# A change to a kernel

A Trainium2 kernel in raw Bass. Each change is traced through the code before it is run; then its result is given, and at the end why.

## The inputs

From the reference program:

~~~python
D_MODEL = 1024
BATCH = 1
SEQ = 512
DEPTH = 2
GRID_W = 64
CTX_LEN = 256
CHUNK = 128
A_HEADS = 4
A_HEAD_DIM = 128
A_W = A_HEADS * A_HEAD_DIM
B_GROUPS = 4
B_GROUP_DIM = 128
B_W = B_GROUPS * B_GROUP_DIM
AB_IN = 3 * A_W + 2 * B_W
AB_OUT = A_W + B_W
C_HEADS = 16
C_KV_HEADS = 4
C_GROUP = C_HEADS // C_KV_HEADS
C_HEAD_DIM = 64
C_Q_W = C_HEADS * C_HEAD_DIM
C_KV_W = C_KV_HEADS * C_HEAD_DIM
C_IN = 2 * C_Q_W + 2 * C_KV_W
WINDOW = 128
Q_BLOCK = 128
ROPE_BASE = 10000.0
NORM_EPS = 1e-6
NEG_INF = -1e30
N_EVEN = (DEPTH + 1) // 2
N_ODD = DEPTH // 2
DEPTH_2 = 1
N_META = 16
SSD_HEAD_DIM = 64
SSD_INNER = D_MODEL
SSD_HEADS = SSD_INNER // SSD_HEAD_DIM
SSD_GROUPS = 2
SSD_STATE = 128
SSD_CONV = 4
SB_HEAD_DIM = 64
SB_WIDTH = D_MODEL
SB_HEADS = SB_WIDTH // SB_HEAD_DIM
MIX_WIDTH = SSD_INNER + SB_WIDTH
D_FF = 256 * ((8 * D_MODEL // 3 + 255) // 256)
FFN_CONV = 3
EPS = 1e-6
XBC_WIDTH = SSD_INNER + 2 * SSD_GROUPS * SSD_STATE
OFF_Z = 0
OFF_XBC = OFF_Z + SSD_INNER
def setup_inputs(seed=0):
    out = dict(first_inputs(seed))
    for name, value in second_inputs(seed + 1).items():
        if name != "x":
            out[name + "_2"] = value
    return out
def setup_inputs(seed=0):
    import zlib
    import numpy as np
    out = dict(_drawn_inputs(seed))
    spreads = {}
    factors = {'ctx': 2.9,
     'norm_g': 5.743,
     'v_norm_g': 8.0,
     'spatial_b': 8.0,
     'sink_logit': 8.0,
     'ssd_conv_b_2': 6.845,
     'ffn_conv_b_2': 8.0}
    for name, (base, spread) in spreads.items():
        noise = np.random.default_rng([zlib.crc32(name.encode()), seed]).standard_normal(out[name].shape)
        drawn = base * np.exp(spread * noise) if base else spread * noise
        out[name] = __import__('jax').numpy.asarray(drawn.astype(out[name].dtype))
    for name, factor in factors.items():
        out[name] = (out[name] * factor).astype(out[name].dtype)
    return out
~~~

## The kernel

This version passes the check below. Parts that the changes do not touch are left out, as marked.

~~~python
from contextlib import ExitStack
import numpy as np
import concourse.bass as bass
from concourse import mybir
ALU = mybir.AluOpType
ACT = mybir.ActivationFunctionType
AX = mybir.AxisListType
F32 = mybir.dt.float32
F32R = mybir.dt.float32r
P = 128
D = 1024
KC = D // P
S = 512
CTX = 256
META = 16
SX = S + CTX
T2 = META + S
PAD = P - META
TP = PAD + T2
NT = TP // P
# ... lines 21 to 78 left out
def shape_constants():
# ... lines 80 to 84 left out
    before = np.where(r[None, :] < r[:, None], 0.0, NEG)
# ... lines 86 to 100 left out
    first, n = {}, 0
    for name, v in parts.items():
        first[name] = n
        n += v.shape[1]
    return np.ascontiguousarray(np.concatenate(list(parts.values()), 1).astype(np.float32)), first
CONST_FIRST = shape_constants()[1]
def two_blocks(nc, x, c, ctx, c_ctx, norm_g, ada_w, ada_b, w_in_ab, v_norm_g, spatial_w, spatial_b,
               w_out_ab, w_in_c, sink_logit, w_out_c, final_g, meta_tokens_2, mix_pre_g_2, w_in_2,
# ... lines 109 to 112 left out
    with stack:
# ... lines 114 to 133 left out
        before = sb("before", [P, P])
# ... lines 135 to 196 left out
        xn_hi, xn_lo, zs, xbc = plan(("xn_hi", [P, KC, T2], F32R), ("xn_lo", [P, KC, T2], F32R),
                                     ("zs", [P, KC, TP]), ("xbc", [P, XC + 1, TP]))
        ys_hi, ys_lo = plan(("ys_hi", [P, KC, T2], F32R), ("ys_lo", [P, KC, T2], F32R),
                            start=stage0 + 2 * size([P, KC, T2]) + size([P, KC, TP]))
        mixer = stage0 + 4 * size([P, KC, T2]) + size([P, KC, TP])
        assert size([P, XC + 1, TP]) <= 2 * size([P, KC, T2])
# ... lines 203 to 217 left out
        v_sb, sb_relu, sb_neg, sb_sum, sb_wT = plan(
            ("v_sb", [P, 2, NT, P]), ("sb_relu", [P, SB_BUFS, T2]), ("sb_neg", [P, SB_BUFS, T2]),
            ("sb_sum", [P, SB_BUFS, T2]), ("sb_wT", [P, SB_BUFS, NT, P]), start=mixer)
        q_odd, = plan(("q_odd", [P, 2, T2]), start=mixer + sum(
            size(shape) for shape in ([P, 2, NT, P], [P, SB_BUFS, T2], [P, SB_BUFS, T2], [P, SB_BUFS, T2], [P, SB_BUFS, NT, P])))
# ... lines 223 to 237 left out
        gemm_ps = [bank(0, 2), bank(2, 2)]
# ... lines 239 to 241 left out
        names = """vec_in x_in consts_in small_in dft_in vec_turned cols_ready cond_zeros cond_ready cond_wide group_ready x_turned ctx_ready x_ready
            vec2_in ada_rows rows_taken rows_turned ada1_in ada_acc hot_ready ada_summed ada_taken ada_sums mod_ready mod1_ready gate1_ready fill_ready raw0 raw1 split_half split slab_done evac0 evac1 slab_taken
# ... lines 244 to 248 left out
            chunk_e seg_ready seg_e ssd_operands ssd_y ssd_state ssd_used
            z_evac seg_sub z_silu gated gated_sq ysb_sq ysb_last mix_sums mix_scales mix_sqrt mix_rows mix_a mix_b post_scales sb_evac sb_vt sb_v sb_scores sb_in sb_l sb_d sb_wr sb_wt sb_wc sb_o sb_y
# ... lines 251 to 271 left out
        def two(ap):
            return ap.rearrange("p (h n) -> p h n", h=2)
# ... lines 274 to 281 left out
        NORMS = {
            "l0": (0, TILES_XC, 0, sq0, hp0), "l1": (1, TILES_XC, 0, sq1, hp1),
            "sbn": (None, TILES_2, PAD, sq2, hp2),
            "post": (2, TILES_2, PAD, sq2, hp2), "ffn": (3, TILES_2, PAD, sq3, hp3),
            "fin": (4, TILES_2, PAD, sq4, hp4)}
# ... lines 287 to 297 left out
        PRE_ROWS = pair_ps[0][:, PAD:TP]
# ... lines 299 to 318 left out
        SBU = [(0, 0)] + [(par, blk) for blk in range(1, NT) for par in range(2)]
# ... lines 320 to 328 left out
        def sb_out(u):
            m, v = divmod(u, len(SBU))
            return NT * m + (v + 1) // 2
# ... lines 332 to 336 left out
        def sb_norm(i):
            if isinstance(i, int) and i == 0:
                return {6: 0, 15: 1}
            if isinstance(i, int):
                return {}
            return {3: 0, 9: 1, 15: 2}
        def sb_norm_chunk(i, j):
            return j if isinstance(i, int) else 3 * i + (j - 1)
        def gated_rows(k):
            return zs[:, k, PAD:TP]
        MIX_PS = {5: 1, 6: 0, 7: 2, 0: 1, 1: 0, 2: 1, 3: 0, 4: 1}
        def mix_ps(k):
            return (gemm_ps + pair_ps[1:])[MIX_PS[k]]
# ... lines 350 to 371 left out
        def sb_live(i, u):
            return u < SBN and not (u < 0 and isinstance(i, int) and i == 0)
        def sb_wait(eng, what, per, i, n):
            if not isinstance(i, int) or per * i + n > 0:
# ... lines 376 to 382 left out
        def _(sp):
# ... lines 384 to 422 left out
            def stream(name, src, begin=0, end=None, beside=None):
                u = 2 if SLABS[name] % 2 == 0 else 1
                g0 = SLAB0[name]
                def load(i, j):
                    if not (isinstance(i, int) and g0 + j + u * i < 2):
                        sp.wait_ge(s["split"], g0 + j - 1 + u * i)
                    sp.dma_start(raw[:, (g0 + j) % 2, :, :], src(i, j)).then_inc(s_raw[(g0 + j) % 2], 16)
                def step(i):
                    for j in range(u):
                        load(i, j)
                    if beside:
                        beside(i)
                end = SLABS[name] // u if end is None else end
                if end - begin == 1:
                    step(begin)
                    return
                with sp.Fori(begin, end) as i:
                    step(i)
            def plain(w, c0):
                return lambda i, j: cols_of(w)[:, :, bass.ds(i * 2 * P + (j * P + c0), P)]
            def ada_beside(layer, c0, it0, ring, dma_sems):
                w = ada_w[layer].rearrange("(h k p) n -> p h k n", p=P, k=KH)
                def load(i):
                    for h in range(ADA_RING):
                        sp.wait_ge(s["ada_acc"], ADA_RING * it0 + h + 1 + ADA_RING * i)
                        sp.dma_start(ring[:, h, :, :], w[:, h, :, bass.ds(i * ADA_W + c0, ADA_W)])\
                          .then_inc(dma_sems[h], 16)
                return load
            stream("uv", plain(w_in_ab, 0), 0, 1)
            sp.wait_ge(s["mod_ready"], 1)
            stream("uv", plain(w_in_ab, 0), 1, 3, ada_beside(0, 2 * D - ADA_W, -1, ada_ring, s_ada_in))
            stream("uv", plain(w_in_ab, 0), 3, 4, ada_beside(1, -3 * ADA_W, -1, ada_ring, s_ada_in))
            stream("ga", plain(w_in_ab, 1024), beside=ada_beside(1, ADA_W, 3, ada_ring, s_ada_in))
            stream("xb", plain(w_in_ab, 1536), beside=ada_beside(1, 3 * ADA_W, 5, ada_ring, s_ada_in))
            stream("gb", plain(w_in_ab, 2048))
            sp.wait_ge(s["ada_summed"], 1)
            f = CONST_FIRST["dft_ch"]
            sp.dma_start(dft_ch[:, :], consts[:, f:f + 2 * P]).then_inc(s["dft_in"], 16)
            f = CONST_FIRST["dft_seq"]
            sp.dma_start(dft_seq[:, :, :, :].rearrange("p a b n -> p (a b n)"),
                         consts[:, f:f + 2 * S * S // P]).then_inc(s["dft_in"], 16)
            sp.wait_ge(s["ada_sums"], 1)
# ... lines 465 to 476 stand in the diff
            stream("kv", plain(w_in_c, 1024))
            stream("gc", plain(w_in_c, 1536))
            stream("wo_c", plain(w_out_c, 0))
            stream("dt", lambda i, j: cols_of(w_in_2)[:, :, OFF_DT:OFF_DT + P])
            stream("xbc", plain(w_in_2, OFF_XBC))
            stream("z", plain(w_in_2, 0))
            g0 = SLAB0["sb"]
            with sp.Fori(0, 4) as i:
                for j in range(6):
                    sp.wait_ge(s["split"], g0 + j - 1 + 6 * i)
                    c0 = (OFF_Q, OFF_K, OFF_V)[j % 3] + (j // 3) * P
                    sp.dma_start(raw[:, (g0 + j) % 2, :, :], cols_of(w_in_2)[:, :, bass.ds(i * 2 * P + c0, P)])\
                      .then_inc(s_raw[(g0 + j) % 2], 16)
            wo2 = w_out_2.rearrange("(h k p) n -> p h k n", h=2, p=P)
            g0 = SLAB0["wo_2"]
            for j, (h, k) in enumerate(MIX_SLABS):
                sp.wait_ge(s["split"], g0 + j - 1)
                sp.dma_start(raw[:, (g0 + j) % 2, :, :], wo2[:, h, :, k * P:(k + 1) * P])\
                  .then_inc(s_raw[(g0 + j) % 2], 16)
            g0 = SLAB0["up"]
            with sp.Fori(0, FC) as i:
                for h in range(2):
                    sp.wait_ge(s["split"], g0 + h - 1 + 2 * i)
                    sp.dma_start(raw[:, (g0 + h) % 2, :, :], cols_of(w_up_2)[:, :, bass.ds(i * P + h * FF, P)])\
# ... lines 501 to 503 left out
            with sp.Fori(0, KC // 2) as i:
                for j in range(2 * len(DOWN)):
                    k0, n = DOWN[j % len(DOWN)]
                    sp.wait_ge(s["split"], g0 + j - 1 + 2 * len(DOWN) * i)
                    sp.dma_start(raw[:, (g0 + j) % 2, 0:n, :],
                                 wd[:, k0:k0 + n, bass.ds(i * 2 * P + j // len(DOWN) * P, P)])\
# ... lines 510 to 515 left out
        def _(pool):
# ... lines 517 to 529 left out
            def slab(i, j, before_it):
                pool.wait_ge(s_raw[j], 16 * i + 16)
                if before_it:
                    pool.wait_ge(s["slab_done"], 2 * i + j - 1)
                split(j)
            def slab_pairs(begin, end):
                with pool.Fori(begin, end) as i:
# ... lines 537 to 551 left out
            for r, copy in ((at_or_after, masks[:, 0, :]), (at_or_before, masks[:, 1, :]), (ident, ident_r[:, :])):
                staged(nc.gpsimd.tensor_scalar(copy, r[:, :], 1.0, 0.0, ALU.mult, ALU.add))
# ... lines 554 to 572 left out
            def gate(k):
                staged(nc.gpsimd.tensor_tensor(gated_rows(k), gated_rows(k), xbc[:, k, PAD:TP], ALU.mult))
# ... lines 575 to 584 left out
            def ysb_square(m):
                pool.wait_ge(s["sb_y"], NT * (m + 1) + 1)
                gather_square(m, ysb[:, m, :], mix_sq[:, 1, :], s["ysb_sq"])
            for g in range(-2, 24):
                slab((g0 + 3 + g) // 2, (g0 + 3 + g) % 2, True)
                if g == 0:
                    pool.wait_ge(s["ssd_used"], NT + 1)
# ... lines 592 to 605 left out
        def _(act):
# ... lines 607 to 626 left out
            def block_squares(name, i, parts, gemm_name=None):
                k0, _, _, sq, _ = NORMS[name]
                for j in range(2):
# ... lines 630 to 634 left out
                    for src, c0, n in parts(bass.ds(2 * i + j, 1)):
                        ins = nc.scalar.activation(sq[:, j:j + 1, c0:c0 + n], src, ACT.Square)
                    ins.then_inc(s["sq"], 1)
            def stream_squares(name, gemm_name, parts):
                with act.Fori(0, KC // 2) as i:
                    block_squares(name, i, parts, gemm_name)
                norm_std(name)
            def norm_hi(name):
                _, _, _, _, hp = NORMS[name]
                hi, _, c = OPERAND[name]
                for k in range(KC):
                    act.wait_ge(s["hp"], HP0[name] + k + 1)
                    for _, c0, n, _, shift in norm_sources(name, k):
                        if shift is None:
                            ins = nc.scalar.copy(hi[:, c + k, c0:c0 + n], hp[:, k % 3, c0:c0 + n])
# ... lines 650 to 653 left out
            def evacuate(name, dst, src, func, squares=None, late=0):
                n, b0 = SLABS[name] // PER[name], BLOCK0[name]
                u = 2 if n % 2 == 0 else 1
                if n == 1:
                    act.wait_ge(s["slab_done"], block_done(name, 1))
                    nc.scalar.activation(dst(0), src(gemm_ps[b0 % 2]), func).then_inc(s_evac[b0 % 2], 1)
                    return
                with act.Fori(0, n // u) as i:
                    for j in range(u):
                        act.wait_ge(s["slab_done"], block_done(name, j + 1) + (late if j == 0 else 0) + u * PER[name] * i)
                        nc.scalar.activation(dst(i * u + j), src(gemm_ps[(b0 + j) % 2]), func)\
# ... lines 665 to 676 left out
            act.sem_inc(s["z_evac"], 1)
# ... lines 678 to 683 left out
            nc.scalar.copy(cond_w[:, :, 0:2], cond[:, :, :]).then_inc(s["cond_wide"], 1)
            def take_rows(j):
                act.wait_ge(s["ada_rows"], j + 1)
                nc.scalar.copy(m_rows[:, j * 4 * P:(j + 1) * 4 * P], ada_rows_at(j)).then_inc(s["rows_taken"], 1)
            nc.scalar.preload_act_table_set("sqrt_and_others")
            take_rows(0)
            for k in range(0, KC, 2):
                act.wait_ge(s["x_turned"], KC + k // 2 + 1)
                nc.scalar.copy(ctxT[:, k:k + 2, :].rearrange("p k n -> p (k n)"), bank(k // 2 % 4))\
# ... lines 693 to 702 left out
            def zdst(b0):
                return lambda b: zT[:, bass.ds(b + b0, 1), :]
# ... lines 705 to 711 left out
            for g in range(4):
# ... lines 713 to 715 left out
                nc.scalar.copy(pq[:, :, :], ps[:, 4 * 512:7 * 512].rearrange("p (t n) -> p t n", t=SX // P))\
# ... lines 717 to 720 left out
            for k in range(KC):
                if k == 0:
                    act.wait_ge(s["slab_done"], SLAB0["wo_ab"])
# ... lines 724 to 727 left out
                nc.scalar.copy(op_hi[:, k, :], y0_chunk(k)).then_inc(s["op_hi"], 1)
# ... lines 729 to 732 left out
            evacuate("q", lambda b: q_t[:, bass.ds(b, 1), :], narrow, ACT.Copy)
            evacuate("kv", lambda b: kv_t[:, bass.ds(b, 1), :], wide, ACT.Copy)
            evacuate("gc", lambda b: g_t[:, bass.ds(b, 1), :], narrow, ACT.Silu)
            def sink_column(par, head):
                nc.scalar.copy(att_scores(par, 0)[:, 0:1], sink_raw[:, head:head + 1]).then_inc(s["sink_col"], 1)
# ... lines 738 to 751 left out
            def copy_turned(u):
                act.wait_ge(s["att_out"], NS + u + 1 - PT_BUFS)
                act.wait_ge(s["p_turned"], u + 1)
                nc.scalar.copy(pT[:, u % PT_BUFS, 0:S], bank(0)).then_inc(s["p_copied"], 1)
            def gated_hi(k):
                act.wait_ge(s["att_gate"], PER_PAIR * (k + 1))
                nc.scalar.copy(op_hi[:, k, 0:S], g_t[:, k, :]).then_inc(s["op_hi"], 1)
# ... lines 759 to 786 left out
            nc.scalar.copy(xn_hi[:, :, 0:META], meta_n[:, :, :]).then_inc(s["meta_hi"], 1)
            for k in range(KC):
                act.wait_ge(s["hp"], HP0["pre"] + k + 1)
                nc.scalar.copy(xn_hi[:, k, META:T2], hp2[:, k % 3, META:T2]).then_inc(s["op_hi"], 1)
            def halves(ps_):
                return seg2(ps_)
            def conv_silu(b, j):
                act.wait_ge(s["conv_in"], b + 1)
                nc.scalar.activation(xbc[:, bass.ds(b, 1), PAD:TP], conv[:, j:j + 1, :], ACT.Silu)\
                  .then_inc(s["conv_done"], 1)
            g0, b0 = SLAB0["xbc"], BLOCK0["xbc"]
            def xbc_pair(i, silu):
                for j in range(2):
                    act.wait_ge(s["slab_done"], g0 + j + 1 + 2 * i)
                    nc.scalar.copy(two(xbc[:, bass.ds(2 * i + j, 1), PAD:TP].rearrange("p a n -> p (a n)")),
                                   halves(gemm_ps[(b0 + j) % 2])).then_inc(s_evac[(b0 + j) % 2], 1)
                    if silu:
                        conv_silu(2 * i + j - 2, j)
            evacuate("dt", lambda b: two(xbc[:, XC, PAD:TP]), halves, ACT.Copy)
            nc.scalar.preload_act_table_set("natural_log_exp_and_others")
            act.wait_ge(s["small_in"], SMALL)
            steps(nc.scalar.activation(neg_a[:, :], a_log[:, :], ACT.Exp))
            act.wait_ge(s["dt_e"], 1)
            steps(nc.scalar.activation(dtm[0:16, 2, :], dtm[0:16, 1, :], ACT.Exp))
            steps.wait()
            nc.scalar.activation(dtm[0:16, 1, :], dtm[0:16, 2, :], ACT.Ln, bias=1.0).then_inc(s["dt_l"], 1)
            nc.scalar.preload_act_table_set("silu_and_others")
            xbc_pair(0, False)
            with act.Fori(1, XC // 2) as i:
                xbc_pair(i, True)
# ... lines 817 to 826 stand in the diff
                if kind == 0:
                    for half in range(2):
                        h = slice(HEAD * half, HEAD * half + HEAD)
                        ins = nc.scalar.activation(two(qs[m][h, half, :]), seg2(gemm_ps[0][h, :]), ACT.Copy,
                                                   scale=ATT_SCALE)
                else:
                    ins = nc.scalar.copy(two((ks, vs)[kind - 1][:, m, :]), seg2(gemm_ps[0]))
                ins.then_inc(s["sb_evac"], 1)
            def clear_other(m):
                for half in range(2):
                    h = slice(HEAD * (1 - half), HEAD * (2 - half))
                    nc.scalar.copy(qs[m][h, half, :], zeros[h, 0:1].to_broadcast([HEAD, T2]))
            def chunk_in(i, j):
                act.wait_ge(s["ssd_used"], max(j, 1) + 2 * i)
                back = bass.ds(i * 2 * P + j * P, P)
                nc.scalar.copy(xst[j % 2][:, :, :], xbc[:, 0:XC, back]).then_inc(s["chunk_in"], 1)
                nc.scalar.copy(dt_t[0:16, :], xbc[0:16, XC, back]).then_inc(s["chunk_in"], 1)
            def chunk(i, j, more):
                for g in range(2):
                    act.wait_ge(s["chunk_acs"], 2 * j + g + 1 + 4 * i)
                    nc.scalar.activation(cexp[:, 8 * g:8 * g + 8, :].rearrange("p h l -> p (h l)"), bank(2, 2),
# ... lines 848 to 876 stand in the diff
            act.wait_ge(s["ssd_used"], NT + 1)
            clear_other(1)
            def sb_logs(i, u):
                m, par, blk, nq, q0, nk, buf = sb_unit(u)
                neg = sb_neg[0:nq, buf, 0:nk]
                act.wait_ge(s["sb_in"], SBN * i + u + 1)
                nc.scalar.activation(neg, neg, ACT.Exp).then_inc(s["sb_l"], 1)
                act.wait_ge(s["sb_l"], 2 * SBN * i + 2 * u + 1)
                nc.scalar.activation(neg, neg, ACT.Ln, bias=1.0).then_inc(s["sb_l"], 1)
            def sb_iteration(i, last):
                for u in range(sb_steps(last)):
                    if sb_live(i, u - 2):
                        m, par, blk, nq, q0, nk, buf = sb_unit(u - 2)
                        w_ps, a = sb_bank(u - 2), sb_tile(u - 2, 1)
                        sb_wait(act, "sb_o", 2 * NT, i, sb_out(u - 2 - SB_BUFS) + 1)
                        act.wait_ge(s["sb_wt"], SBN * i + u - 1)
                        ins = nc.scalar.copy(sb_wT[0:META, buf, 0, 0:nq], w_ps[0:META, 0:nq])
                        if blk:
                            ins = nc.scalar.copy(sb_wT[:, buf, 1:1 + blk, :].rearrange("p a n -> p (a n)"),
# ... lines 896 to 901 left out
                    if u in sb_norm(i):
# ... lines 903 to 905 left out
                        nc.scalar.activation(ys_hi[:, bass.ds(sb_norm_chunk(i, j), 1), :],
                                             zs[:, bass.ds(sb_norm_chunk(i, j), 1), PAD:TP], ACT.Identity,
                                             scale=cols[:, 0, bass.ds(sb_norm_chunk(i, j) + COL["ssd_norm"], 1)])\
# ... lines 909 to 914 left out
                    if u in SB_TAKE and (u <= len(SBU) or not last):
                        m, kind, g = SB_TAKE[u]
                        take(m, kind, g0 + 3 + g + 1 + 6 * i)
# ... lines 918 to 920 left out
            def take_mix(k, src):
                nc.scalar.copy(two(mixT[:, k, :]), halves(src)).then_inc(s["mix_a"], 1)
            def take_early(k):
                act.wait_ge(s["slab_done"], g0m + k + 1)
# ... lines 925 to 927 left out
                take_mix(k, gemm_ps[0])
            sb_logs(0, 0)
            sb_iteration(0, False)
            with act.Fori(1, SB_PAIRS // 2 - 1) as i:
# ... lines 932 to 934 left out
            act.wait_ge(s["sb_y"], SB_PAIRS * NT + 1)
# ... lines 936 to 941 left out
            for n, k in enumerate(MIX_ORDER):
                if k >= MIX_EARLY:
                    act.wait_ge(s["slab_done"], g0m + KC + n + 1)
# ... lines 945 to 951 left out
            nc.scalar.activation(stat[:, 0:NT], mix_n[:, 30:35], ACT.Sqrt).then_inc(s["std"], 1)
# ... lines 953 to 959 left out
            with act.Fori(0, FC) as i:
# ... lines 961 to 963 left out
                nc.scalar.copy(f_hi[:, bass.ds(i, 1), :], fgl[:, :].unsqueeze(1)).then_inc(s["ffn_hi"], 1)
            evacuate("down", lambda b: two(fT[:, bass.ds(b, 1), :].rearrange("p a n -> p (a n)")), halves,
                     ACT.Copy, ("fin", fT))
            for t in range(1, S // P, 2):
                act.wait_ge(s["out_turned"], t + 1)
                nc.scalar.copy(y_out[:, t, :], (gemm_ps + pair_ps)[t][:, :]).then_inc(s["out_ready_act"], 1)
        @block.vector
        def _(dve):
# ... lines 972 to 987 left out
            def stream_adds(name):
                clear_sum(name)
                with dve.Fori(0, KC // 2) as i:
# ... lines 991 to 1067 left out
            with dve.Fori(0, ADA_B0) as i:
                steps.begin(i, 2 * KC)
                for h in range(ADA_RING):
                    dve.wait_ge(s_ada_in[h], 16 + 16 * i)
                    ada_products(h, ada_ring[:, h, :, :], lambda c_: ada_acc[:, bass.ds(i, 1), c_, :].rearrange("p a n -> p (a n)"))
# ... lines 1073 to 1097 left out
            def fourier_gate(g):
                dve.wait_ge(s["seq_dft"], g + 1)
                f_ps = gemm_ps[g % 2]
# ... lines 1101 to 1129 left out
            def add_gated(name, layer, with_ctx, norm):
                b0 = BLOCK0[name]
                clear_sum(norm)
                def blocks(i, adds):
                    for j in range(2):
                        dve.wait_ge(s["slab_done"], block_done(name, j + 1) + 2 * i)
                        o = gemm_ps[(b0 + j) % 2]
                        gate = mod[:, bass.ds(2 * i + (24 * layer + 2 * KC + j), 1), :]
                        x_k = xT[:, bass.ds(2 * i + j, 1), META:T2]
                        ins = nc.vector.scalar_tensor_tensor(x_k, o[:, 0:S].unsqueeze(1), gate[:, 0, 0:1], x_k,
                                                             ALU.mult, ALU.add)
                        if with_ctx:
                            c_k = ctxT[:, bass.ds(2 * i + j, 1), :]
# ... lines 1143 to 1149 left out
                with dve.Fori(1, KC // 2) as i:
# ... lines 1151 to 1165 left out
            with dve.Fori(0, KC) as i:
                steps.begin(i, 5)
                q_k = q_t[:, bass.ds(i, 1), :]
# ... lines 1169 to 1257 left out
            for k in range(KC):
                b = BLOCK0["wo_c"] + k
                dve.wait_ge(s["slab_done"], block_done("wo_c", k + 1))
                nc.vector.scalar_tensor_tensor(lat(k), gemm_ps[b % 2][:, 0:S], mod[:, 24 + 2 * KC + k, 0:1], lat(k),
# ... lines 1262 to 1304 left out
            steps(nc.vector.memset(xbc[:, :, 0:PAD], 0.0))
            steps(nc.vector.memset(prev[:, :], 0.0))
            all_evacuated(dve, "dt")
            dtr = xbc[0:16, XC, PAD:TP]
# ... lines 1309 to 1321 left out
            with dve.Fori(0, XC // 2) as i:
                steps.begin(i, 2 * (taps - 1))
                for j in range(2):
                    xk = xbc[:, bass.ds(2 * i + j, 1), :]
                    def w_col(k):
                        return cols[:, 1, bass.ds(2 * i + (j + XC * k), 1)]
                    dve.wait_ge(s_evac[(b0 + j) % 2], 2 + (b0 + j) // 2 + i)
                    dve.wait_ge(s["conv_done"], 2 * i + j + 1)
                    steps(nc.vector.tensor_scalar(conv[:, j:j + 1, :], xk[:, :, PAD:TP], w_col(taps - 1),
                                                  cols[:, 1, bass.ds(2 * i + (j + VEC_B["conv_b"]), 1)],
                                                  ALU.mult, ALU.add))
                    for k in range(1, taps):
                        steps.wait()
                        o = conv[:, j:j + 1, k:T2]
                        ins = nc.vector.scalar_tensor_tensor(o, xk[:, :, PAD:TP - k], w_col(taps - 1 - k), o,
# ... lines 1337 to 1344 left out
            dve.sem_inc(s["ssd_used"], 1)
# ... lines 1346 to 1359 left out
            def chunk(i, j, more):
# ... lines 1361 to 1394 left out
                if more:
                    chunk_start(i, j + 1)
                dve.wait_ge(s["ssd_y"], j + 1 + 2 * i)
                ins = nc.vector.tensor_tensor(xbc[:, 0:KC, bass.ds(i * 2 * P + j * P, P)], xst_t[:, 0:KC, :],
                                              pair_ps[0][:, :].rearrange("p (k l) -> p k l", k=KC), ALU.add)
                if not more:
                    ins.then_inc(s["ssd_used"], 1)
# ... lines 1402 to 1407 left out
                nc.vector.tensor_tensor(prev[:, :], prev[:, :], pair_ps[1][:, :], ALU.add).then_inc(s["ssd_used"], 1)
            chunk_start(0, 0)
            with dve.Fori(0, NT // 2) as i:
                steps.begin(i, 2 * 14)
                for j in range(2):
                    chunk(i, j, True)
                steps.end(NT // 2)
            chunk(NT // 2, 0, False)
            dve.wait_ge(s["ssd_used"], NT + 1)
# ... lines 1417 to 1428 left out
            def sb_iteration(i, last):
                for u in range(sb_steps(last)):
                    if u - 1 in sb_norm(i):
                        j = sb_norm(i)[u - 1]
                        if not isinstance(i, int) or j:
# ... lines 1434 to 1437 left out
                        nc.vector.scalar_tensor_tensor(ys_lo[:, bass.ds(sb_norm_chunk(i, j), 1), :],
                                                       zs[:, bass.ds(sb_norm_chunk(i, j), 1), PAD:TP],
                                                       cols[:, 0, bass.ds(sb_norm_chunk(i, j) + COL["ssd_norm"], 1)],
                                                       ys_hi[:, bass.ds(sb_norm_chunk(i, j), 1), :].bitcast(F32),
                                                       ALU.mult, ALU.subtract)\
                          .then_inc(s["op_ready"], 1)
                    if sb_live(i, u - SB_SKEW) and sb_outputs(u - SB_SKEW):
# ... lines 1445 to 1447 left out
                        dve.wait_ge(s["sb_o"], 2 * NT * i + h + 1)
                        o = sb_bank(u - SB_SKEW)[:, 0:n].unsqueeze(1)
                        nc.vector.tensor_copy(ysb[:, bass.ds(2 * i + m, 1), q0:q0 + n], o).then_inc(s["sb_y"], 1)
# ... lines 1451 to 1461 left out
                    if u % len(SBU) == 1 and u < SBN:
                        m = u // len(SBU)
                        dve.wait_ge(s["sb_vt"], 2 * i + m + 1)
                        steps(nc.vector.tensor_copy(v_sb[0:META, m, 0, :], gemm_ps[0][0:META, 0:P]))
                        steps(nc.vector.tensor_copy(v_sb[:, m, 1:NT, :].rearrange("p t n -> p (t n)"),
                                                    gemm_ps[0][:, P:NT * P]))
# ... lines 1468 to 1473 left out
            with dve.Fori(1, SB_PAIRS // 2 - 1) as i:
# ... lines 1475 to 1487 left out
            dve.wait_ge(s["slab_done"], SLAB0["wo_2"])
# ... lines 1489 to 1511 left out
            for n, k in enumerate(MIX_ORDER):
                if k < MIX_EARLY:
                    dve.wait_ge(s["slab_done"], SLAB0["wo_2"] + KC + n + 1)
                    nc.vector.tensor_tensor(two(mixT[:, k, :]), two(mixT[:, k, :]), seg2(mix_ps(k)), ALU.add)\
# ... lines 1516 to 1518 left out
            nc.vector.scalar_tensor_tensor(mix_n[:, 30:35], pair_ps[1][:, 0:NT], 1.0 / D, mix_n[:, 15:20],
# ... lines 1520 to 1527 left out
            with dve.Fori(0, FC) as i:
                steps.begin(i, 4)
                def w_col(k):
                    return cols[:, 2, bass.ds(i + FC * k, 1)]
                dve.wait_ge(s["slab_done"], g0 + 1 + 2 * i)
                steps.wait()
                nc.vector.tensor_tensor(two(gp[:, 2:2 + T2]), seg2(gemm_ps[b0 % 2]), two(rstd_ffn[:, :]), ALU.mult)\
                  .then_inc(s_evac[b0 % 2], 1)
                dve.wait_ge(s_evac[b0 % 2], 2 + b0 // 2 + i)
                steps(nc.vector.tensor_scalar(gacc[:, :], gp[:, 2:2 + T2], w_col(2),
                                              cols[:, 1, bass.ds(i + VEC_B["ffn_b"], 1)], ALU.mult, ALU.add))
# ... lines 1539 to 1547 left out
                dve.wait_ge(s["slab_done"], g0 + 2 + 2 * i)
                nc.vector.tensor_tensor(two(fgl[:, :]), seg2(gemm_ps[(b0 + 1) % 2]), two(gacc[:, :]), ALU.mult)\
# ... lines 1550 to 1553 left out
                steps(nc.vector.tensor_tensor(f_lo[:, bass.ds(i, 1), :], fgl[:, :].unsqueeze(1),
                                              f_hi[:, bass.ds(i, 1), :].bitcast(F32), ALU.subtract))
# ... lines 1556 to 1561 left out
            for t in range(0, S // P, 2):
                dve.wait_ge(s["out_turned"], t + 1)
                nc.vector.tensor_copy(y_out[:, t, :], (gemm_ps + pair_ps)[t][:, :]).then_inc(s["out_ready"], 1)
        @block.tensor
        def _(pe):
# ... lines 1567 to 1584 left out
            def products(o, hi, lo, w_h, w_l, kn, k0, segs, first, last, slab_end=True, ready=None, rest=None):
                for k in range(kn):
# ... lines 1587 to 1590 left out
                    a, z = first and k == 0, last and k == kn - 1
# ... lines 1592 to 1597 left out
                if slab_end:
                    ins.then_inc(s["slab_done"], 1)
            def gemm(name, hi, lo, segs, ready=None, cuts=((0, KC),), beside=None):
# ... lines 1601 to 1603 left out
                def body(i, ready=None):
                    for jb in range(u):
                        b = b0 + jb
                        pe.wait_ge(s_evac[b % 2], 1 + b // 2 + (i if u == 2 else 0))
                        for h, (k0, kn) in enumerate(cuts):
# ... lines 1609 to 1611 left out
                            products(gemm_ps[b % 2], hi, lo, w_hi[:, slot, :, :], w_lo[:, slot, :, :], kn, k0, segs,
# ... lines 1613 to 1617 left out
                if n > u:
                    with pe.Fori(1, n // u) as i:
# ... lines 1620 to 1713 left out
            for g in range(4):
# ... lines 1715 to 1736 left out
                o = gemm_ps[g % 2]
# ... lines 1738 to 1813 left out
            def values(st, part):
# ... lines 1815 to 1821 left out
                elif att_lasts(2 * st + 2):
# ... lines 1823 to 1851 left out
            ins.then_inc(s["pre_sums"], 1)
            pe.wait_ge(s["pre_scales"], 2)
            for t, (c0, n) in enumerate(TILES_2):
                ins = mm(PRE_ROWS[:, c0:c0 + n], pre_r[0:n, 4 + t:5 + t].to_broadcast([n, P]), ident[0:n, 0:n],
                         start=True, stop=True)
            ins.then_inc(s["pre_rows"], 1)
            for t, (c0, n) in enumerate(TILES_X):
                ins = mm(FINAL_ROWS[:, c0:c0 + n], pre_r[:, t:t + 1].to_broadcast([P, P]), ident[:, :],
                         start=True, stop=True)
            ins.then_inc(s["final_rows"], 1)
            gemm("dt", xn_hi, xn_lo, SEG_2, ready=OP_DONE["y1"])
            gemm("xbc", xn_hi, xn_lo, SEG_2)
            all_evacuated(pe, "xbc")
            def slab_chunk(slot, k):
                products(gemm_ps[0], xn_hi, xn_lo, w_hi[:, slot, k:k + 1, :], w_lo[:, slot, k:k + 1, :], 1, k,
                         SEG_2, k == 0, k == KC - 1, k == KC - 1)
            g0z = SLAB0["z"]
            def z_chunks(t, j, k0, k1):
                for k in range(k0, k1):
                    if k == 0:
# ... lines 1872 to 1886 stand in the diff
                for k in range(KC):
                    nc.tensor.transpose(bank(2, 2)[:, k * P:(k + 1) * P], xst[j % 2][:, k, :], ident[:, :])
                for g in range(2):
                    nc.tensor.transpose(pair_ps[1][:, g * P:(g + 1) * P], xst[j % 2][:, KC + g, :], ident[:, :])
                nc.tensor.transpose(pair_ps[1][:, 2 * P:2 * P + H], dt_t[0:H, :], ident[0:H, 0:H])\
                    .then_inc(s["chunk_turned"], 1)
            def chunk(i, j, more):
                xst_t, xdt_t, t = xst[j % 2], xdt[j % 2], 2 * i + j
                pe.wait_ge(s["chunk_scaled"], j + 1 + 2 * i)
                for g in range(2):
                    if g:
                        pe.wait_ge(s["seg_sub"], 2 * j + 1 + 4 * i)
                    for h in range(8):
                        ins = mm(bank(2, 2)[:, h * P:(h + 1) * P], adt[:, 8 * g + h:8 * g + h + 1].to_broadcast([P, P]),
                                 tri[:, :], start=True, stop=True)
                    ins.then_inc(s["chunk_acs"], 1)
                    if g == 0:
                        pe.wait_ge(s["ssd_used"], j + 1 + 2 * i)
                        mm(pair_ps[1][:, S:S + H], tri[:, :], adt[:, :], start=True, stop=True)
                        mm(pair_ps[1][:, S + H:S + 2 * H], ones[:, :], adt[:, :], start=True, stop=True)
                        for c in range(2):
                            ins = mm(pair_ps[1][:, S + P + c * P:S + 2 * P + c * P], xst_t[:, KC + c, :],
# ... lines 1909 to 1921 stand in the diff
                for h in range(H):
                    o = pair_ps[0][HEAD * (h % 2):HEAD * (h % 2) + HEAD, (h // 2) * P:(h // 2 + 1) * P]
                    mm(o, xdt_t[:, h * HEAD:(h + 1) * HEAD], seg[:, h, :], start=True, stop=False)
                    ins = mm(o, prev[:, h * HEAD:(h + 1) * HEAD], cexp[:, h, :], start=False, stop=True)
                ins.then_inc(s["ssd_y"], 1)
                if not more:
                    return
                pe.wait_ge(s["chunk_b"], j + 2 + 2 * i)
                for g in range(2):
                    ins = mm(pair_ps[1][:, g * S:(g + 1) * S], b_tok[:, j % 2, g * P:(g + 1) * P],
                             xdd[:, g * S:(g + 1) * S], start=True, stop=True)
                ins.then_inc(s["ssd_state"], 1)
            chunk_turn(0, 0)
            with pe.Fori(0, NT // 2) as i:
                for j in range(2):
                    chunk(i, j, True)
            chunk(NT // 2, 0, False)
            g0 = SLAB0["sb"]
            def sb_chunk(i, g, k):
                if k == 0:
                    pe.wait_ge(s["split"], g0 + 3 + g + 1 + 6 * i)
                    if g % 3:
                        pe.wait_ge(s["sb_evac"], 3 + g + 6 * i)
# ... lines 1945 to 1951 stand in the diff
                pe.wait_ge(s["sb_evac"], 3 * m + 2 + 6 * i)
                held = [w + u // SBN * SBN for w in SB_HELD[u % SBN]]
                outputs = [w for w in held if sb_outputs(w)]
                turned = [w for w in held if not sb_outputs(w)]
                if outputs:
                    sb_wait(pe, "sb_y", 2 * NT, i, sb_out(outputs[-1]) + 2)
                if turned:
                    sb_wait(pe, "sb_wc", SBN, i, turned[-1] + 1)
                z_ps = sb_bank(u)
                if blk == 0:
                    pe.sem_inc(s["pe_gate"], 1)
                    for half in range(2):
                        ins = mm(z_ps[32 * half:32 * half + 32, 0:META], qs[m % 2][:, half, 0:32],
                                 ks[:, m % 2, 0:META], start=True, stop=True)
                else:
                    q_u = qs[m % 2][:, par, q0:q0 + nq]
                    if SB_BANKS[u % SBN][1] == 1:
                        ins = mm(z_ps[:, 0:nk], q_u, ks[:, m % 2, 0:nk], start=True, stop=True)
                    else:
                        mm(z_ps[:, S - META:S], q_u, ks[:, m % 2, 0:META], start=True, stop=True)
                        ins = mm(z_ps[:, S:S + blk * P], q_u, ks[:, m % 2, META:nk], start=True, stop=True)
                ins.then_inc(s["sb_scores"], 1)
            g0m = SLAB0["wo_2"]
            def mix_products(n, k0, k1):
                h, k = MIX_SLABS[n]
                o = gemm_ps[0] if n < MIX_EARLY else mix_ps(k)
                if k0 == 0:
                    pe.wait_ge(s["split"], g0m + n + 1)
                hi, lo = ((ys_hi, ys_lo), (xn_hi, xn_lo))[h]
                slot = (g0m + n) % 2
                products(o, hi, lo, w_hi[:, slot, k0:k1, :], w_lo[:, slot, k0:k1, :], k1 - k0, k0, SEG_2,
                         k0 == 0 and (h == 0 or k < MIX_EARLY), k1 == KC and (h == 1 or k < MIX_EARLY), k1 == KC,
                         ready=OP_DONE["ssd"] if n == KC else None)
            def mix_early(c, n):
                for c in range(c, c + n):
                    if c == 0:
                        pe.wait_ge(s["sb_v"], SB_PAIRS)
                        pe.wait_ge(s["op_ready"], OP_DONE["ssd"])
                    elif c % KC == 0:
# ... lines 1991 to 1999 stand in the diff
                        if j < chunks:
                            sb_chunk(i, chunk // KC, chunk % KC)
                            chunk += 1
                        if j == 0 and sb_scored(u + 1, last):
                            sb_scores(i, u + 1)
                    if tail:
                        mix_early(early, MIX_STEP // 2)
                    if u % len(SBU) == 1 and u < SBN:
                        m = u // len(SBU)
                        pe.wait_ge(s["sb_evac"], 3 * m + 3 + 6 * i)
                        for t in range(NT):
                            n, c0 = (META, 0) if t == 0 else (P, META + (t - 1) * P)
                            ins = nc.tensor.transpose(gemm_ps[0][0:n, t * P:(t + 1) * P], vs[:, m, c0:c0 + n],
                                                      ident[:, :])
                        ins.then_inc(s["sb_vt"], 1)
                    if sb_live(i, u - 1):
                        m, par, blk, nq, q0, nk, buf = sb_unit(u - 1)
                        o = sb_bank(u - 1)
                        pe.wait_ge(s["sb_wr"], SBN * i + u)
# ... lines 2019 to 2051 left out
            with pe.Fori(1, SB_PAIRS // 2 - 1) as i:
                sb_iteration(i, False)
            sb_iteration(SB_PAIRS // 2 - 1, True)
            pe.wait_ge(s["sb_y"], SB_PAIRS * NT + 1)
# ... lines 2056 to 2061 left out
            mm(sums[:, 0:2 * NT], zeros[:, :], zeros[:, 0:2 * NT], start=True, stop=True)
# ... lines 2063 to 2065 left out
            mix_sum(NT, mix_sq[:, 1, :])
            pe.wait_ge(s["ysb_last"], 1)
            mix_sum(NT, sq2[:, 0, :]).then_inc(s["mix_sums"], 1)
# ... lines 2069 to 2089 left out
            for first in range(0, S // P, 2):
                for k in range(KC):
                    pe.wait_ge(s["norm_done"], 16 + (k + 1 if first == 0 else KC))
                    for t in range(first, first + 2):
                        ins = nc.tensor.transpose((gemm_ps + pair_ps)[t][:, k * P:(k + 1) * P],
# ... lines 2095 to 2097 left out
INPUTS = ["x", "c", "ctx", "c_ctx", "norm_g", "ada_w", "ada_b", "w_in_ab", "v_norm_g", "spatial_w", "spatial_b",
          "w_out_ab", "w_in_c", "sink_logit", "w_out_c", "final_g", "meta_tokens_2", "mix_pre_g_2", "w_in_2",
# ... lines 2100 to 2112 left out
def build(nc, inputs):
    arrays, args = {}, []
    for name in INPUTS:
# ... lines 2116 to 2118 left out
        elif name not in ("ada_w", "meta_tokens_2"):
# ... lines 2120 to 2127 left out
~~~

## The check

Each version is built for the chip and then run in the instruction-level simulator with its race detector on. The run must end, and the outputs must be finite and agree with the reference within bounds. A version can fail by a data race, a semaphore race, a deadlock, NaN or inf, wrong values, a read of memory that it has not written, or a refusal by the build. The simulator fills memory that was never written with NaN and refuses most reads of bytes that still belong to an earlier tile.

## Change 1, to the kernel above

~~~diff
--- before.py
+++ after.py
@@ -465,12 +465,12 @@
             sp.dma_start(sw[:, :, :], spatial_w.rearrange("h q p -> q h p")).then_inc(s["small_in"], 16)
             sp.dma_start(s_bias[:, :, :], spatial_b.partition_broadcast(P)).then_inc(s["small_in"], 16)
             stream("wo_ab", plain(w_out_ab, 0))
-            stream("q", plain(w_in_c, 0), 0, 1)
+            stream("q", plain(w_in_c, 0), 0, 2)
             sp.wait_ge(s["op_ready"], OP_DONE["l1"])
             w_gate = ada_w[1].rearrange("(h k p) n -> p h k n", p=P, k=KH)
             for h in range(ADA_RING):
                 sp.dma_start(ada_ring1[:, h, :, :], w_gate[:, h, :, 3 * D - ADA_W:3 * D]).then_inc(s["ada1_in"], 16)
-            stream("q", plain(w_in_c, 0), 1)
+            stream("q", plain(w_in_c, 0), 2)
             for name, dst in (("cos", cos), ("sin", sin)):
                 f = CONST_FIRST[name]
                 sp.dma_start(dst[:, :], consts[:, f:f + S]).then_inc(s["consts_in"], 16)
@@ -817,10 +817,9 @@
             for j in range(2):
                 conv_silu(XC - 2 + j, j)
             g0z = SLAB0["z"]
-            def take_z(t, j):
-                act.wait_ge(s["slab_done"], g0z + j + 1 + 2 * t)
-                nc.scalar.copy(two(zs[:, bass.ds(2 * t + j, 1), PAD:TP].rearrange("p a n -> p (a n)")),
-                               halves(gemm_ps[0])).then_inc(s["z_evac"], 1)
+            def take_z(n):
+                act.wait_ge(s["slab_done"], g0z + n + 1)
+                nc.scalar.copy(two(zs[:, n, PAD:TP]), halves(gemm_ps[0])).then_inc(s["z_evac"], 1)
             g0 = SLAB0["sb"]
             def take(m, kind, done):
                 act.wait_ge(s["slab_done"], done)
@@ -848,29 +847,28 @@
                                          ACT.Exp).then_inc(s["chunk_e"], 1)
                     if g == 0 and more:
                         chunk_in(i, j + 1)
+                    elif g == 0:
+                        act.wait_ge(s["ssd_used"], NT)
+                        clear_other(0)
+                        take(0, 0, g0 + 1)
                 if more:
-                    take_z(2 * i + j, 0)
-                else:
-                    act.wait_ge(s["ssd_used"], NT)
-                    clear_other(0)
-                    take(0, 0, g0 + 1)
+                    take_z(2 * (2 * i + j) + 1)
                 act.wait_ge(s["dec_in"], j + 1 + 2 * i)
                 nc.scalar.activation(dec[:, :], acs[:, :], ACT.Exp).then_inc(s["dec_ready"], 1)
                 for g in range(2):
                     act.wait_ge(s["seg_ready"], 2 * j + g + 1 + 4 * i)
                     nc.scalar.activation(seg[:, 8 * g:8 * g + 8, :], seg[:, 8 * g:8 * g + 8, :], ACT.Exp)\
                       .then_inc(s["seg_e"], 1)
-                if more:
-                    take_z(2 * i + j, 1)
-                else:
+                if more and 2 * i + j < NT - 2:
+                    take_z(2 * (2 * i + j) + 2)
+                elif not more:
                     take(0, 1, g0 + 2)
             act.wait_ge(s["dt_ready"], 1)
             chunk_in(0, 0)
             nc.scalar.preload_act_table_set("natural_log_exp_and_others")
-            with act.Fori(0, NT // 2) as i:
-                for j in range(2):
-                    chunk(i, j, True)
-            chunk(NT // 2, 0, False)
+            take_z(0)
+            for t in range(NT):
+                chunk(t // 2, t % 2, t < NT - 1)
             act.wait_ge(s["z_evac"], KC + 1)
             nc.scalar.activation(zs[:, :, PAD:TP], zs[:, :, PAD:TP], ACT.Silu).then_inc(s["z_silu"], 1)
             nc.scalar.preload_act_table_set("natural_log_exp_and_others")
@@ -1872,15 +1870,13 @@
                         pe.wait_ge(s["split"], g0z + j + 1 + 2 * t)
                         pe.wait_ge(s["z_evac"], j + 1 + 2 * t)
                     slab_chunk((g0z + j) % 2, k)
+            z_chunks(0, 0, 0, KC)
             H = 16
             def first_chunks(g, k0, k1):
                 for k in range(k0, k1):
                     if k == 0:
                         pe.wait_ge(s["split"], SLAB0["sb"] + 3 + g + 1)
-                        if g > -3:
-                            pe.wait_ge(s["sb_evac"], 3 + g)
-                        else:
-                            pe.wait_ge(s["z_evac"], KC + 1)
+                        pe.wait_ge(s["sb_evac"], 3 + g)
                     slab_chunk((SLAB0["sb"] + 3 + g) % 2, k)
             def chunk_turn(i, j):
                 pe.wait_ge(s["chunk_in"], 2 * j + 2 + 4 * i)
@@ -1909,13 +1905,13 @@
                                      xst_t[:, KC + 2 + c, :], start=True, stop=True)
                         ins.then_inc(s["chunk_sums"], 1)
                     if more:
-                        z_chunks(t, 0, 4 * g, 4 * g + 4)
+                        z_chunks(t, 1, 4 * g, 4 * g + 4)
                     else:
-                        first_chunks(-3, 4 * g, 4 * g + 4)
+                        first_chunks(-2, 4 * g, 4 * g + 4)
                 if not more:
-                    first_chunks(-2, 0, KC)
+                    first_chunks(-1, 0, KC)
                 else:
-                    z_chunks(t, 1, 0, KC)
+                    z_chunks(t, 2, 0, KC)
                     pe.wait_ge(s["seg_sub"], 2 * j + 2 + 4 * i)
                     chunk_turn(i, j + 1)
                 pe.wait_ge(s["ssd_operands"], j + 1 + 2 * i)
@@ -1945,7 +1941,6 @@
                     else:
                         pe.wait_ge(s["sb_v"], 1 + g // 3 + 2 * i)
                 slab_chunk((g0 + 3 + g) % 2, k)
-            first_chunks(-1, 0, KC // 2)
             pe.wait_ge(s["ssd_used"], NT + 1)
             def sb_scores(i, u):
                 m, par, blk, nq, q0, nk, buf = sb_unit(u)
@@ -1991,9 +1986,12 @@
                         pe.wait_ge(s["mix_a"], c // KC)
                     mix_products(c // KC, c % KC, c % KC + 1)
             def sb_iteration(i, last):
-                chunk = -4
+                first = isinstance(i, int) and i == 0
+                chunk = 0 if first else -4
                 for u in range(sb_steps(last)):
                     chunks = SB_CHUNKS.get(u, 0) if u <= len(SBU) or not last else 0
+                    if first and u == 0:
+                        chunks = 0
                     tail = last and u in MIX_TAIL
                     early = (u - MIX_TAIL[0]) * MIX_STEP
                     for j in range(max(chunks, 1)):
~~~

### Trace

1. The diff, hunk by hunk:
   - SP: the "q" stream is cut after trip 2 instead of trip 1 (`raw`, `s_raw`, `split`, `ada1_in`).
   - ACT `take_z(n)`: indexed by slab number; reads `gemm_ps[0]`, writes `zs[:, n, PAD:TP]`, increments `z_evac`.
   - ACT `chunk`: in the last chunk `clear_other(0)` and `take(0, 0, ...)` move between the two exponentials; otherwise `take_z(2t+1)` and `take_z(2t+2)`.
   - ACT loop: unrolled over `range(NT)`, with `take_z(0)` in front.
   - PE: `z_chunks(0, 0, 0, KC)` runs before the first `chunk_turn`; slabs inside each chunk shift by one; the last chunk runs `first_chunks(-2)` and a full `first_chunks(-1)`; the half slab after the loop goes.
   - PE `sb_iteration`: the first iteration starts at `chunk = 0` and runs no chunks at u=0.

2. Constants: META=16, S=512, so T2=528, PAD=112, TP=640, NT=5, KC=8. `z_evac` starts at 1 through `act.sem_inc`.

3. SP hunk. With u=2, `stream("q", ..., 0, 2)` loads q slabs 0 to 3 before the `op_ready` wait. Could slabs 2 and 3 need something that SP issues only later? Slab 2 waits `split` >= g0+1 (q0 split) and slab 3 waits g0+2 (q1 split). Where the pool's rule is `slab_done >= n-1`, splitting q1 needs `slab_done` >= g0, which is all of `wo_ab`, whose loads are already issued. Norm l1 follows `wo_ab`, so SP was going to pass that point in any case. The pool lines at that place are left out. Each raw slot keeps its own `s_raw` semaphore and its reload follows the split, so two DMAs in flight never share one. The second call covers trips 2 and 3, so all eight slabs load once.

4. PE z slabs against ACT. Slab n=2t+j waits `z_evac` >= n+1, meaning n takes done.
   - Start: slab 0 waits for 1, already there; `all_evacuated(pe, "xbc")` precedes it, so `gemm_ps[0]` is free.
   - t=0: slab 1 waits for 2 (`take_z(0)`), slab 2 for 3 (`take_z(1)`).
   - t=2: slab 5 waits for 6, slab 6 for 7.
   - t=3: slab 7 waits for 8, given by `take_z(6)` at the end of ACT's t=2, since 2 < NT-2=3. Slab 8 waits for 9, given by `take_z(7)`.

   ACT at t=3 issues no ninth take. Every z slab is taken once.

5. Slab 8 at t=3: is it the right work? It uses `split` >= g0z+9 and slot g0z%2. With z's eight slabs followed by sb, this is sb slab 0, the old `first_chunks(-3)`, whose waits were `split` >= SLAB0["sb"]+1 and `z_evac` >= KC+1=9. The numbers match, and `slab_chunk` is the same function. The slab table itself is left out, but the SP stream order is z, then sb.

6. Could ACT and PE block each other in chunks 0 to 3? ACT issues `chunk_in(0,0)`, then `take_z(0)`, which waits for slab 0. PE does slab 0 first, then `chunk_turn`, whose `chunk_in` is already issued. In chunk t, PE's slab 2t+1 is split over g=0 and g=1. Its second half follows `seg_sub` of g=0, which follows an ACT exponential that ACT issues before `take_z(2t+1)`. Slab 2t+2 needs only `take_z(2t+1)`, which ACT places before `dec_in`. No circle forms.

7. The last chunk, t=4 (i=2, j=0). PE g=0 waits `ssd_used` >= 5, then `first_chunks(-2)` waits `sb_evac` >= 1. ACT, after the g=0 exponential, waits `ssd_used` >= 5 (initial 1 plus four chunks) and takes slab 0, done at t=3. PE g=1 then needs `seg_sub` >= 9, from DVE. Next `first_chunks(-1)` waits `sb_evac` >= 2, which comes only after ACT has passed `dec_in` and both `seg_ready` waits. Do those need PE work behind the wait? They follow `chunk_sums` and the two `chunk_acs`, all issued earlier. `ssd_y` comes later, but DVE waits for it only after operands and its chunk body. The DVE body is mostly left out; no printed line shows it needing later PE work before `seg_ready`.

8. Pool for sb slab 2 (g=-1): `split` of it needs `slab_done` >= g0+1, reached at t=3, and it is ahead of the `ssd_used` >= NT+1 wait at g=0. The weights reach PE without waiting for the end of the SSD. Slot reuse is also sound: g=0 waits `slab_done` >= g0+2, so slab 1 has finished.

9. `sb_iteration` counts. Before, u=0 in iteration 0 ran from chunk -4, the second half of slab -1. Now `first_chunks(-1, 0, KC)` has produced it all and incremented `slab_done`; u=0 is skipped and counting begins at 0. That agrees only if `SB_CHUNKS[0]` is 4; the table is left out. A bound exists: transposes at u=1 wait `sb_evac` >= 3, the V take of slab -1, and `sb_chunk` for g=0 waits `sb_v` >= 1, which comes after those transposes. So slab -1 must end by u=1 and slab 0 cannot start at or before u=1, consistent with 4 at u=0. Iterations from 1 on, symbolic or int, keep -4, and the previous iteration still ends with half a slab.

10. Earlier write to `zs`. Is an earlier tenant still read when `take_z(0)` runs? The write follows `dt_ready`, `ssd_used` >= 1 (DVE past the convolution) and `slab_done` g0z+1 (PE past xbc). ACT's own `conv` reads lie before it in its queue and are of another buffer, not `zs`. `xn_hi` and `xn_lo` are separate in the `plan`. Earlier tenants' plans are left out.

11. Earlier write of `qs[0]`: it follows `ssd_used` >= 5, carried by DVE's final `prev` update of chunk 3, after `ssd_state`. That wait is unchanged; what moved is one ACT exponential, g=1, now behind it. `gemm_ps[0]` is handed over by `slab_done` one way and `sb_evac` the other, so PE and ACT do not meet in its banks. The collision described on the Trainium skill's PSUM page does not arise.

12. Operands: `two(zs[:, n, PAD:TP])` is a two-dimensional slice split into halves of 264, matching `halves(gemm_ps[0])`. `bass.ds` with ints was already used by `chunk_in(0, 0)`. The final Silu waits `z_evac` >= 9, met after `take_z(7)`.

13. Weighing: no fault met. The riskiest new access is PE's write of sb slab 2 into `gemm_ps[0]` inside the last chunk, closed by `pool`'s early split and `pe.wait_ge(s["sb_evac"], 3 + g)`. What remains open is the hidden `SB_CHUNKS` entry and hidden DVE order. The forecast is a pass.

Verdict before the run: it passes the check (chance of passing: 82 in 100).

### Result

The version passed the check. It also gave the right result on a Trainium2 chip.

## Why change 1 passed

A near version deadlocked:

~~~text
DeadlockException: Deadlock detected!
simulate(): machine quiescent with 56 timeline(s) still parked — deadlock:
  core 0 I-1042: parked on SemWait { wait: SyncWait { sync_type: semaphore, id: 132, ant_name: Some("s_slab_done"), wait_mode: sem_ge_imm, wait_value: Some(79), wait_reg: None }, receive_overhead_ns: 8 }
  core 0 I-10645: parked on SemWait { wait: SyncWait { sync_type: semaphore, id: 219, ant_name: Some("s_sb_evac"), wait_mode: sem_ge_imm, wait_value: Some(1), wait_reg: None }, receive_overhead_ns: 29 }
~~~

From that version to this one:

~~~diff
--- before.py
+++ after.py
@@ -848,10 +848,10 @@
                     if g == 0 and more:
                         chunk_in(i, j + 1)
+                    elif g == 0:
+                        act.wait_ge(s["ssd_used"], NT)
+                        clear_other(0)
+                        take(0, 0, g0 + 1)
                 if more:
                     take_z(2 * (2 * i + j) + 1)
-                else:
-                    act.wait_ge(s["ssd_used"], NT)
-                    clear_other(0)
-                    take(0, 0, g0 + 1)
                 act.wait_ge(s["dec_in"], j + 1 + 2 * i)
                 nc.scalar.activation(dec[:, :], acs[:, :], ACT.Exp).then_inc(s["dec_ready"], 1)
~~~

The tight place is the last chunk (`i=2`, `j=0`). At g=0 PE issues `chunk_acs`, then the first half of `first_chunks(-2, ...)`, whose first trip runs `pe.wait_ge(s["sb_evac"], 3 + g)`, that is `sb_evac` >= 1. Only ACT's `take(0, 0, g0 + 1)` can supply that value. PE issues the g=1 `chunk_acs` behind this wait.

Here ACT runs the take under `elif g == 0`, before its g=1 wait `act.wait_ge(s["chunk_acs"], 2 * j + g + 1 + 4 * i)`, which asks for 10. The take needs only `ssd_used` >= 5 and sb slab 0, which PE finished at t=3 as slab 8 of `z_chunks`.

The near version kept the take after the g loop. ACT then waited for `chunk_acs` 10 and PE for `sb_evac` 1, each issued behind the other's wait. The message shows I-10645 parked on `s_sb_evac` >= 1, a value that, of the printed waits, only this PE wait asks for. I-1042 on `s_slab_done` >= 79 is likely Pool: slabs counted from the column widths put sb's first at 77, so 79 is the split of sb slab 3, held up behind PE. The ACT wait is not among the two timelines printed. The deciding rule, an increment must not stand behind a wait that needs it, comes from the code's issue order.

The trace in hindsight. The forecast was right. Step 7 decided it: ACT "after the g=0 exponential" takes slab 0, before PE's `seg_sub` >= 9 and the g=1 work; its numbers recount.

Step 6 is false in "needs only `take_z(2t+1)`": `z_chunks` also waits `split`, `g0z + j + 1 + 2 * t`, which is g0z+3+2t for that slab. Pool supplies it, so no circle follows.

Step 13 named sb slab 2 as the riskiest access; the near version broke at slab 1, already covered by step 7.

Step 7 (DVE order), step 9 (`SB_CHUNKS`), and the Pool rule and earlier tenants in steps 3 and 10 rested on left-out lines. The simulator pass settles these doubts for the check; the chip run separately gave the right result.

To carry over. When a matmul slab moves between two steps of a loop on one engine, check that the evacuation it waits for is issued on the other engine before that engine's wait for the later step.
